# A change to a kernel

A Trainium2 kernel in Tile for eight cores. Each change is traced through the code before it is run; then its result is given, and at the end why.

## The inputs

From the reference program:

~~~python
D_MODEL = 1024
BATCH = 1
SEQ = 1024
DEPTH = 1
HEAD_DIM = 64
FOX_HEADS = 8
FOX_WIDTH = FOX_HEADS * HEAD_DIM
DIFF_HEADS = 4
DIFF_QK_DIM = 64
DIFF_V_DIM = 2 * DIFF_QK_DIM
DIFF_WIDTH = DIFF_HEADS * DIFF_V_DIM
MIX_WIDTH = FOX_WIDTH + DIFF_WIDTH
D_FF = ((8 * D_MODEL + 767) // 768) * 256
BLOCK_Q = 128
EPS = 1e-6
NEG_INF = -1e30
SPLIT_SIZES = (
    FOX_WIDTH,
    FOX_WIDTH,
    FOX_WIDTH,
    FOX_HEADS,
    2 * DIFF_HEADS * DIFF_QK_DIM,
    2 * DIFF_HEADS * DIFF_QK_DIM,
    DIFF_WIDTH,
)
IN_WIDTH = sum(SPLIT_SIZES)
MIX_WIDTH_2 = D_MODEL
POOL_WIDTH = MIX_WIDTH_2 // 2
POOL_WINDOWS = (2, 4, 8, 16)
N_POOL_GROUPS = len(POOL_WINDOWS)
POOL_GROUP = POOL_WIDTH // N_POOL_GROUPS
NA_WIDTH = MIX_WIDTH_2 - POOL_WIDTH
NA_HEAD_DIM = 64
NA_HEADS = NA_WIDTH // NA_HEAD_DIM
GRID_W = 64
WIN_ROWS = 8
WIN_COLS = 16
COL_BLOCK = 16
COL_BAND = 2 * WIN_COLS
N_COL_BLOCKS = GRID_W // COL_BLOCK
D_FF_2 = 4 * D_MODEL
IN_WIDTH_2 = POOL_WIDTH + 3 * NA_WIDTH
def setup_float32(seed=0):
    out = dict(first_inputs(seed))
    for name, value in second_inputs(seed + 1).items():
        if name != "x":
            out[name + "_2"] = value
    return out
def setup_float32(seed=0):
    import zlib
    import numpy as np
    out = dict(_drawn_inputs(seed))
    spreads = {}
    factors = {'lambda_k1': 3.017,
     'lambda_q2': 3.182,
     'diff_norm_g': 4.685,
     'ffn_norm_g': 4.048,
     'norm_mix_g_2': 4.786,
     'norm_mlp_g_2': 3.349,
     'final_g_2': 2.875}
    for name, (base, spread) in spreads.items():
        noise = np.random.default_rng([zlib.crc32(name.encode()), seed]).standard_normal(out[name].shape)
        drawn = base * np.exp(spread * noise) if base else spread * noise
        out[name] = __import__('jax').numpy.asarray(drawn.astype(out[name].dtype))
    for name, factor in factors.items():
        out[name] = (out[name] * factor).astype(out[name].dtype)
    return out
def setup_inputs():
    return {k: jnp.asarray(v).astype(jnp.bfloat16) for k, v in setup_float32(0).items()}
~~~

## The kernel

This version passes the check below. Parts that the changes do not touch are left out, as marked.

~~~python
import concourse.bass as bass
from concourse import mybir
from concourse.kernels.custom_comms.mesh import tile_mesh_allgather_device, tile_mesh_alltoall_device
F32 = mybir.dt.float32
BF = mybir.dt.bfloat16
FH = mybir.dt.float16
AF = mybir.ActivationFunctionType
ALU = mybir.AluOpType
AX = mybir.AxisListType
G = [list(range(8))]
C8 = ("core_a", "core_b", "hbm")
EPS = 1e-6
# ... lines 13 to 35 left out
def _body(tc, nc, ins, outs, cst, wts, big, wk, psp, tpp, drp):
    def after(b, a):
        tc.add_manual_dep(b.ins, a.ins.name, mybir.DependencyInfo(mybir.DependencyClass.NoSync, mybir.DependencyReason.DATA), reason="order")
# ... lines 39 to 43 left out
    class InOrder:
        def __init__(self, eng):
            self.eng, self.on, self.last = eng, True, None
        def order(self, on):
            self.on, self.last = on, None
        def __getattr__(self, name):
            f = getattr(self.eng, name)
            def g(*a, **k):
                r = f(*a, **k)
                if self.on:
                    if self.last is not None:
# ... lines 55 to 58 left out
    V, A, P, T, S = nc.vector, nc.scalar, nc.gpsimd, InOrder(nc.tensor), nc.sync
    V = InOrder(V)
    V.order(False)
    def ps():
        return psp.tile([128, 512], F32, name="ps")
    def tpb(dt=FH):
        return tpp.tile([128, 1024], dt, name="tp")
    def tpf():
# ... lines 67 to 77 stand in the diff
        eng.dma_start(out=t_[:], in_=ap.rearrange("(o n) -> o n", o=1).broadcast_to([128, n]))
        return t_
    x_d = ins["x"][0]
    xa = wts.tile([128, 8192], BF, name="xa")
    xs = [xa[:, t * 1024:(t + 1) * 1024] for t in range(8)]
    def load_x(ts_):
        for t in ts_:
            S.dma_start(out=xs[t], in_=x_d[t * 128:(t + 1) * 128, :])
    load_x(range(4))
    zw = cst.tile([128, 512], BF, name="zw")
    V.memset(zw[:], 0.0)
    def warm(n):
        p_ = ps()
        for _ in range(n):
            T.matmul(p_[:], lhsT=zw[:, 0:128], rhs=zw[:], start=True, stop=True)
    warm(5)
    ident = cst.tile([128, 128], BF, name="ident")
    identh = cst.tile([128, 128], FH, name="identh")
    identf = cst.tile([128, 128], F32, name="identf")
    onesb = cst.tile([128, 128], BF, name="onesb")
    onesf = cst.tile([128, 128], F32, name="onesf")
    epst = cst.tile([128, 1], F32, name="epst")
    P.memset(onesb[:], 1.0)
    P.affine_select(out=ident[:], in_=onesb[:], pattern=[[1, 128]], compare_op=ALU.is_equal, fill=0.0, base=0, channel_multiplier=-1)
    P.memset(onesf[:], 1.0)
    P.memset(epst[:], EPS)
    eps2 = cst.tile([128, 1], F32, name="eps2")
    P.memset(eps2[:], EPS * EPS)
    P.affine_select(out=identf[:], in_=onesf[:], pattern=[[1, 128]], compare_op=ALU.is_equal, fill=0.0, base=0, channel_multiplier=-1)
    g_mix = col("g_mix", ins["mix_norm_g"][0], 8)
    sp = S.partition_id()
    w_in = ins["w_in"][0].rearrange("(k p) n -> p k n", p=128)
    W0 = wts.tile([128, 3072], BF, name="W0")
    WA0 = W0[:, 0:2048].rearrange("p (k n) -> p k n", k=8)
    for o, c in ((0, 0), (64, 1544), (128, 512), (192, 2056)):
# ... lines 113 to 127 stand in the diff
    mhalf = cst.tile([128, 4], F32, name="mhalf")
    P.memset(mhalf[:], -0.5)
    trif = cst.tile([128, 128], F32, name="trif")
    P.affine_select(out=trif[:], in_=onesf[:], pattern=[[1, 128]], compare_op=ALU.is_ge, fill=0.0, base=0, channel_multiplier=-1)
    cmask = cst.tile([128, 128], BF, name="cmask")
    zb = cst.tile([128, 128], BF, name="zb")
    P.memset(zb[:], 0.0)
    P.affine_select(out=cmask[:], in_=zb[:], pattern=[[-1, 128]], compare_op=ALU.is_ge, fill=NEG, base=0, channel_multiplier=1)
# ... lines 136 to 141 left out
    P.tensor_copy(my[:], tab[:, bass.ds(pp, 1), :].rearrange("p a b -> p (a b)"))
    vp = V.partition_id()
    hT = big.tile([128, 8, 1024], BF, name="hT")
    junk = wk.tile([128, 1024], BF, name="junk", bufs=1)
    ss8 = cst.tile([128, 8], F32, name="ss8")
    r8 = cst.tile([128, 8], F32, name="r8")
    rb = big.tile([128, 1024], F32, name="rb")
    def rsq(a_, name):
        l = wk.tile([128, a_.shape[1]], F32, name=name + "l", bufs=2)
        r = wk.tile([128, a_.shape[1]], F32, name=name, bufs=2)
# ... lines 152 to 161 stand in the diff
        for k in range(8):
            T.transpose(pt[:, k * 128:(k + 1) * 128], xs[t][:, k * 128:(k + 1) * 128], ident[:])
        o_, i_ = hT[:, :, t * 128:(t + 1) * 128], pt[:].rearrange("p (k j) -> p k j", k=8)
        if t == 6:
            sq_(t)
            sq_(7)
            ac.append(A.copy(o_, i_))
        else:
            dv.append(V.tensor_copy(o_, i_))
            if t < 6:
                sq_(t)
    def sq_(t):
        ac.append(A.activation(out=junk[:], in_=xs[t], func=AF.Square, scale=1.0 / 32, accum_out=ss8[:, t:t + 1]))
    def rms(hf):
        c4 = slice(hf * 4, hf * 4 + 4)
        cs = slice(hf * 512, hf * 512 + 512)
        l = wk.tile([128, 4], F32, name="l8", bufs=2)
        ac.append(A.activation(out=l[:], in_=ss8[:, c4], func=AF.Ln, bias=epst[:, 0:1]))
        ac.append(A.activation(out=r8[:, c4], in_=l[:], func=AF.Exp, scale=-0.5))
        pb = ps()
        for j in range(4):
# ... lines 183 to 192 stand in the diff
    P.memset(Ekd[:], 0.0)
    P.memset(Ekd[:, :, 3:5], 64.0)
    P.memset(Ekd[:, :, 5:7], -64.0)
    Ekf = big.tile([128, 8, 8], FH, name="Ekf")
    P.tensor_copy(Ekf[:], Ekd[:])
    Ekn = big.tile([128, 8, 8], FH, name="Ekn")
# ... lines 199 to 202 left out
    V.tensor_scalar(Ekd[:, :, 0:2], pos[:], my[:, 0:1], 1.0 / 64, op0=ALU.mult, op1=ALU.mult)
    def k_extras(E, kT, lo):
        pt = tpb()
# ... lines 206 to 209 left out
    def proj_qk(hf, qk):
        cs = slice(hf * 512, hf * 512 + 512)
        for wo, (a, b), sc in (((0, (qf, qd), 0.125), (128, (kf, kd), 1.0))[qk],):
            p_ = ps()
            for k in range(8):
                T.matmul(p_[:], lhsT=WA[:, k, wo:wo + 128], rhs=hT[:, k, cs], start=(k == 0), stop=(k == 7))
        def evac():
            for o_, lo in ((b, 64), (a, 0)):
                dv.append(V.scalar_tensor_tensor(out=o_[lo:lo + 64, cs], in0=p_[lo:lo + 64, :], scalar=sc, in1=rb[lo:lo + 64, cs], op0=ALU.mult, op1=ALU.mult))
        return evac
    def proj_v(ts_):
        for t in ts_:
            p_ = ps()
# ... lines 223 to 242 left out
    dv.append(V.tensor_tensor(out=WV[:, :, 0:64], in0=WF[:], in1=g_mix[:].unsqueeze(2).broadcast_to([128, 8, 64]), op=ALU.mult))
    dv.append(V.tensor_tensor(out=WV[:, :, 192:193], in0=WL[:], in1=g_mix[:].unsqueeze(2), op=ALU.mult))
# ... lines 245 to 257 left out
    Wo = wts.tile([128, 8, 1024], BF, name="Wo")
    S.dma_start(out=Wo[:], in_=ins["w_out"][0].rearrange("(k p) n -> p k n", p=128))
    Wgu = wts.tile([128, 16 * 352], BF, name="Wgu")
    Wg = Wgu[:, 0:2816].rearrange("p (k n) -> p k n", k=8)
    Wu = Wgu[:, 2816:5632].rearrange("p (k n) -> p k n", k=8)
    S.dma_start(out=Wg, in_=ins["w_gate"][0].rearrange("(k p) n -> p k n", p=128))
    S.dma_start(out=Wu, in_=ins["w_up"][0].rearrange("(k p) n -> p k n", p=128))
    FT = (128, 128, 96)
    Wd = wts.tile([128, 3, 1024], BF, name="Wd")
    for i, n in enumerate(FT):
        S.dma_start(out=Wd[0:n, i, :], in_=ins["w_down"][0][i * 128:i * 128 + n, :])
    w_in2 = ins["w_in_2"][0].rearrange("(k p) n -> p k n", p=128)
    W2 = wts.tile([128, 8, 256], BF, name="W2")
    for o, c in ((0, 512), (64, 1024), (128, 1536), (192, 0)):
        S.dma_start(out=W2[:, :, o:o + 64], in_=w_in2[:, :, bass.ds(sp * 64 + c, 64)])
    Wo2 = wts.tile([128, 8, 1024], BF, name="Wo2")
    S.dma_start(out=Wo2[:], in_=ins["w_out_2"][0].rearrange("(k p) n -> p k n", p=128))
    Wp = wts.tile([128, 4, 128], BF, name="Wp")
    S.dma_start(out=Wp[:], in_=ins["w_pool_2"][0].rearrange("g c d -> c g d"))
    Wu2 = wts.tile([128, 8, 512], BF, name="Wu2")
# ... lines 278 to 290 stand in the diff
    gsq = cst.tile([128, 8, 128], BF, name="gsq")
# ... lines 292 to 297 stand in the diff
    for i in range(2):
        V.scalar_tensor_tensor(out=junk[:, 0:64], in0=lams[2 * i][:], scalar=1.0, in1=lams[2 * i + 1][:], op0=ALU.mult, op1=ALU.mult, accum_out=e12[:, i:i + 1])
    A.activation(out=e12[:], in_=e12[:], func=AF.Exp)
    nlam = cst.tile([128, 1], F32, name="nlam")
    V.tensor_tensor(out=nlam[:], in0=e12[:, 1:2], in1=e12[:, 0:1], op=ALU.subtract)
    V.tensor_scalar(nlam[:], nlam[:], -0.2, None, op0=ALU.add)
    def decay():
        az = wk.tile([128, 8], F32, name="az")
        V.scalar_tensor_tensor(out=az[:], in0=z[:], scalar=-1.0, in1=z[:], op0=ALU.mult, op1=ALU.max)
        A.activation(out=az[:], in_=az[:], func=AF.Exp, scale=-1.0)
        A.activation(out=az[:], in_=az[:], func=AF.Ln, bias=1.0)
        lf = wk.tile([128, 8], F32, name="lf")
        V.scalar_tensor_tensor(out=lf[:], in0=z[:], scalar=0.0, in1=az[:], op0=ALU.min, op1=ALU.subtract)
        inc = wk.tile([128, 8], F32, name="inc")
        V.tensor_tensor_scan(out=inc[:], data0=onesf[:, 0:8], data1=lf[:], initial=0.0, op0=ALU.mult, op1=ALU.add)
        V.tensor_tensor(out=inc[:], in0=inc[:], in1=lf[:], op=ALU.subtract)
        dec.append((lf, inc))
    def decay2():
        lf, inc = dec[0]
# ... lines 317 to 319 left out
        r1 = wk.tile([128, 8], F32, name="r1", bufs=1)
        A.activation(out=r1[:], in_=pc[:, 0:8], func=AF.Copy, scale=-1.0 / 64)
        P.tensor_copy(Ekf[:, :, 0], r1[:])
        P.tensor_tensor(out=r1[:], in0=r1[:], in1=Ekf[:, :, 0], op=ALU.subtract)
        P.tensor_copy(Ekf[:, :, 1], r1[:])
        P.tensor_tensor(out=r1[:], in0=r1[:], in1=Ekf[:, :, 1], op=ALU.subtract)
        P.tensor_copy(Ekf[:, :, 2], r1[:])
    dec = []
    class Unit:
        def __init__(self, t, kts, qT, kT, rows, lo, Eq, bias_qk, bias_kq, vap, dv, lcol, out_ap, add_max=False):
            self.__dict__.update(locals())
            self.qs = slice(t * 128, (t + 1) * 128)
            self.ch = [kts[i:i + 4] for i in range(0, len(kts), 4)]
        def scores(self):
# ... lines 334 to 336 left out
            for ci, c in enumerate(self.ch):
                p_ = ps()
# ... lines 339 to 365 left out
        def maxima(self):
            lo = self.lo
            pt = tpb(BF)
            T.transpose(pt[lo:lo + 8, 0:128], self.Eq[:, self.t, :], ident[:])
            self.i_max = V.tensor_scalar(self.qT[lo:lo + 8, self.qs], pt[lo:lo + 8, 0:128], 1.0 / 64, None, op0=ALU.mult).ins
        def probs(self):
            self.PT = wk.tile([128, 1024], FH, name="PT", bufs=3)
            for ci, c in enumerate(self.ch):
                p_ = ps()
# ... lines 375 to 382 left out
        def values(self):
# ... lines 384 to 388 left out
            rl = wk.tile([128, 1], F32, name="rl", bufs=4)
# ... lines 390 to 409 left out
    def new_Eq(name):
        Eq = big.tile([128, 8, 8], BF, name=name)
        P.memset(Eq[:], 0.0)
        P.memset(Eq[:, :, 0:3], 4096.0)
        return Eq
    def causal_qk(t):
# ... lines 416 to 422 stand in the diff
        qt = Qd[:]
        S.dma_start(out=qt.rearrange("(q f) -> q f", q=64), in_=zf[:])
        rp = ins["rpb_2"][0][0]
        S.dma_start(
            out=bass.AP(tensor=qt.tensor, offset=qt.offset + 2 * 96 + 1, ap=[[19 * 96 + 1, 64], [96, 15], [1, 31]]),
            in_=rp.unsqueeze(0).broadcast_to([64, 15, 31]),
        )
        TB = cst.tile([128, 18, 64], BF, name="TB")
        q3 = qt.rearrange("(q s f) -> q s f", q=64, f=96)
        for i in range(2):
            S.dma_start(out=TB[i * 64:(i + 1) * 64, :, :], in_=q3[:, 1 - i:19 - i, 16:80])
        c0 = cst.tile([128, 1], F32, name="c0")
        for i in range(2):
            P.iota(c0[i * 64:(i + 1) * 64, :], pattern=[[0, 1]], base=-8, channel_multiplier=1, allow_small_or_imprecise_dtypes=True)
# ... lines 437 to 443 left out
        P.tensor_tensor(out=ok[:], in0=ok[:], in1=kc[:], op=ALU.mult)
        ng = cst.tile([128, 64], F32, name="ng")
        P.tensor_scalar(ng[:], ok[:], 1.0, -NEG, op0=ALU.subtract, op1=ALU.mult)
        P.tensor_tensor(out=TB[:], in0=TB[:], in1=ok[:].unsqueeze(1).broadcast_to([128, 18, 64]), op=ALU.mult)
        P.tensor_tensor(out=TB[:], in0=TB[:], in1=ng[:].unsqueeze(1).broadcast_to([128, 18, 64]), op=ALU.add)
# ... lines 449 to 452 left out
        TI = cst.tile([128, 18, 64], BF, name="TI")
        P.tensor_tensor(out=TI[:], in0=TB[:], in1=rm[:].unsqueeze(2).broadcast_to([128, 18, 64]), op=ALU.add)
# ... lines 455 to 457 left out
        P.tensor_scalar(nh_[:, 0:1], my[:, 1:2], -1.0, None, op0=ALU.mult)
        b1 = cst.tile([128, 3, 128], F32, name="b1")
        P.tensor_scalar(b1[:], dd[:], nh_[:, 0:1], None, op0=ALU.is_ge)
        P.tensor_scalar(dd[:], dd[:], my[:, 1:2], None, op0=ALU.is_lt)
        BM = cst.tile([128, 3, 128], BF, name="BM")
        P.tensor_tensor(out=BM[:], in0=b1[:], in1=dd[:], op=ALU.mult)
        TF = cst.tile([128, 3, 128], F32, name="TF")
        for v, b_ in enumerate((512, 0, 896)):
            P.iota(TF[:, v, :], pattern=[[1, 128]], base=b_, channel_multiplier=0, allow_small_or_imprecise_dtypes=True)
# ... lines 467 to 474 stand in the diff
            P.tensor_tensor(out=SB[:, v, 1, :], in0=SB[:, v, 1, :], in1=ident[:], op=ALU.subtract)
        qn = big.tile([128, 1024], FH, name="qn")
        kn = big.tile([128, 1024], FH, name="kn")
        P.memset(qn[64:72, :], 64.0)
        vu = big.tile([128, 8, 129], FH, name="vu")
        P.memset(vu[:, :, 0:1], 1.0)
        Eqn = new_Eq("Eqn")
        return zf, TB, TI, SB, qn, kn, vu, Eqn
    sD = big.tile([128, 8, 128], FH, name="sD")
    sF = big.tile([128, 8, 64], FH, name="sF")
    Eqd, Eqf = new_Eq("Eqd"), new_Eq("Eqf")
    rD = big.tile([128, 8, 128], FH, name="rD")
    rF = big.tile([128, 8, 64], FH, name="rF")
    units = [Unit(t, list(range(t + 1)), qd, kd, slice(0, 128), 0, Eqd, causal_qk(t), causal_kq(t), lambda kt: vt[:, kt, 65:194], 128, 128, sD[:, t, :]) for t in range(8)]
# ... lines 489 to 491 left out
    mT = big.tile([128, 8, 128], FH, name="mT")
    x1T = rb[:].rearrange("p (k j) -> p k j", k=8)
    x2 = big.tile([128, 1024], F32, name="x2")
    x2T = x2[:].rearrange("p (k j) -> p k j", k=8)
    y = big.tile([128, 1024], F32, name="y")
    yT = y[:].rearrange("p (k j) -> p k j", k=8)
    own = big.tile([128, 4, 256], FH, name="own")
    on1 = cst.tile([128, 128], BF, name="on1")
    late.append(lambda: P.memset(on1[:], 1.0))
    def heads_T(r_, k0):
        pt = tpb()
        f_ = r_.rearrange("p a b -> p (a b)")
# ... lines 504 to 508 left out
    def out_proj(W, ks, base, out, tail=None):
        pp_ = [ps(), ps()]
        for hh in range(2):
            for f in range(4):
                ft = hh * 4 + f
                for i, k in enumerate(ks):
                    T.matmul(pp_[hh][:, f * 128:(f + 1) * 128], lhsT=W[:, k, ft * 128:(ft + 1) * 128], rhs=mT[:, k, :], start=(i == 0), stop=(i == 3))
        for f0, nf in ((0, 4), (4, 2), (6, 2)):
            o = (f0 % 4) * 128
            V.tensor_tensor(out=out[:, f0:f0 + nf, :], in0=pp_[f0 // 4][:, o:o + nf * 128].rearrange("p (a b) -> p a b", b=128), in1=base(f0, nf), op=ALU.add)
            if tail is not None:
                tail(f0, nf)
    def sq_sum(xT, accs):
        def go(f0, nf):
            sq = wk.tile([128, 512], BF, name="sq", bufs=2)
            A.activation(out=sq[:, 0:nf * 128], in_=xT[:, f0:f0 + nf, :].rearrange("p a b -> p (a b)"), func=AF.Square)
            for w, acc in accs:
# ... lines 526 to 541 stand in the diff
            for i in range(4):
                cc.wait_inc(cc.sems[i], inc, acquire=[parts[i]])
    def diff_a():
        rD4 = rD[:].rearrange("p (h c) d -> p h c d", c=2)
        P.tensor_scalar(df[:], rD4[:, :, 1, :], nlam[:, 0:1], None, op0=ALU.mult)
        P.tensor_tensor(out=df[:], in0=df[:], in1=rD4[:, :, 0, :], op=ALU.add)
    def diff_s():
        ss4 = wk.tile([128, 4], F32, name="ss4", bufs=1)
        for h in range(4):
            V.scalar_tensor_tensor(out=junk[:, 0:128], in0=df[:, h, :], scalar=1.0 / 128, in1=df[:, h, :], op0=ALU.mult, op1=ALU.mult, accum_out=ss4[:, h:h + 1])
        dec.append(rsq(ss4[:], "r4"))
    def diff_n():
        r4 = dec[-1]
        V.tensor_tensor(out=dn[:], in0=df[:], in1=r4[:].unsqueeze(2).broadcast_to([128, 4, 128]), op=ALU.mult)
    def diff_t():
        pt = tpb()
# ... lines 558 to 566 left out
    attend(units, {
# ... lines 568 to 572 left out
        7: [lambda: k_extras(Ekf, kf, 64)],
        12: [lambda: tile_mesh_alltoall_device(tc, rD[:], sD[:], replica_groups=G)],
        13: [diff_a],
        17: [lambda: V.order(True)],
    }, {17: [diff_s], 18: [diff_n], 19: [diff_t]}, {i: 1 + (i > 15) for i in range(10, 20)})
    tile_mesh_alltoall_device(tc, rF[:], sF[:], replica_groups=G)
# ... lines 579 to 675 stand in the diff
        for t in range(4 * h, 4 * h + 4):
            js = [j for j in (-1, 0, 1) if 0 <= t + j < 8]
            v = 1 if t == 0 else 2 if t == 7 else 0
            for i, j in enumerate(js):
                T.matmul(p_[:, (t % 4) * 64:(t % 4) * 64 + 64], lhsT=SB[:, v, j + 1, :], rhs=vu[:, t + j, 65:129], start=(i == 0), stop=(i == len(js) - 1))
        A.copy(sP[:, 4 * h:4 * h + 4, :], p_[:, 0:256].rearrange("p (a b) -> p a b", a=4))
    rP = rD[:].rearrange("p a b -> p (a b)")[:, 0:512].rearrange("p (a b) -> p a b", a=8)
    def pool_a():
        pt = tpb()
        rP2 = rP[:].rearrange("p a b -> p (a b)")
        for i in range(4):
            T.transpose(pt[:, i * 128:(i + 1) * 128], rP2[:, i * 128:(i + 1) * 128], identh[:])
        A.copy(pT[:].rearrange("p a b -> p (a b)"), pt[:, 0:512])
    def pool_b():
        p_ = ps()
        for i in range(4):
            T.matmul(p_[:, i * 128:(i + 1) * 128], lhsT=Wp[:, i, :], rhs=pT[:, i, :], start=True, stop=True)
        V.tensor_tensor(out=mT[:, 0:4, :], in0=p_[:].rearrange("p (a b) -> p a b", a=4), in1=psc[:].unsqueeze(2).broadcast_to([128, 4, 128]), op=ALU.mult)
    def pool_c():
        out_proj(Wo2, (0, 1, 2, 3), lambda f, n: yT[:, f:f + n, :], yT)
    pT = big.tile([128, 4, 128], FH, name="pT")
# ... lines 697 to 699 left out
    for t in range(8):
        tb = (TI if 2 <= t <= 5 else TB)[:].rearrange("p s f -> p (s f)")
        def bqk(c, t=t, tb=tb):
            s0 = (2 * (c[0] - t) + 8) * 64
            return 0, tb[:, s0:s0 + 128 * len(c)], 128 * len(c)
        def bkq(kt, t=t, tb=tb):
            s0 = (2 * (kt - t) + 8) * 64
# ... lines 707 to 712 stand in the diff
        9: [lambda: V.order(True), pool_a],
    }, {10: [pool_b]}, {10: 1, 11: 1})
    rN = rF[:]
    tile_mesh_alltoall_device(tc, rN[:], sN[:], replica_groups=G)
    pool_c()
# ... lines 718 to 729 stand in the diff
    P0 = (0, 0, 64)
    ob = [(hT[:].rearrange("p a b -> p (a b)") if c == 1 else Wo2f)[P0[c]:P0[c] + n, :].rearrange("p (a b) -> p a b", a=8) for c, (_, n) in enumerate(TK)]
# ... lines 732 to 788 stand in the diff
            for f in range(8):
                T.matmul(ss[p0:p0 + n, 0:1], lhsT=self.sq[:, f * n:(f + 1) * n], rhs=on1[:, 0:1], start=(f == 0), stop=(f == 7))
# ... lines 791 to 806 stand in the diff
        up(0, True)
# ... lines 808 to 821 stand in the diff
        cA.store()
        up(2, False)
# ... lines 824 to 835 stand in the diff
            inc = cc.remote_dma_broadcast_einops(ob[k.c], k.of, remote_sem=cc.sems[i], repeat="R p f -> S p R f")
        for i in range(2):
            cc.wait_inc(cc.sems[i], inc, acquire=[ob[1 + i]])
    cB.store()
    cC.store()
~~~

## The check

Each version is built for the chip and then run in the instruction-level simulator with its race detector on. The run must end, and the outputs must be finite and agree with the reference within bounds. A version can fail by a data race, a semaphore race, a deadlock, NaN or inf, wrong values, a read of memory that it has not written, or a refusal by the build. The simulator fills memory that was never written with NaN and refuses most reads of bytes that still belong to an earlier tile. Tile gives a tile its slot at its first write; tiles of one tag take their slots in the order in which the code first writes them, while other ready work may be reordered; a deadlock over slots is found when the kernel is built. The race detector takes semaphore waits and drains, with what follows from them, as order. Queue order serves between TensorE's matmuls and transposes, except in the row-tile case below; on another engine it does not order a compute instruction's write after an earlier compute instruction's read, whatever the distance. It also counts as data races, when nothing orders them, two engines on one PSUM bank and 32-partition quadrant, reads included; two matmuls from different row tiles of one tiling mode into one bank and quadrant; and two Pool instructions in which different Q7 cores both read or both write the same 16 partitions, the cores being counted from each operand's start partition. A wait on an engine's compute instruction covers its earlier compute instructions. Most reads of SBUF or PSUM bytes last written under another tensor's name are refused, padding included.

## Change 1, to the kernel above

~~~diff
--- before.py
+++ after.py
@@ -67,11 +67,11 @@
         return tpp.tile([128, 512], F32, name="tp")
     late, later = [], []
     A.preload_act_table_set("natural_log_exp_and_others")
-    def col(name, ap, k):
+    def col(name, ap, k, sc=1.0):
         t_ = cst.tile([128, k], BF, name=name)
         (S if late else A).dma_start(out=t_[:], in_=ap.rearrange("(k p) -> p k", p=128))
         f_ = cst.tile([128, k], F32, name=name + "f")
-        (late if name in ("g_mix", "g_ffn", "g_dif") else later).append(lambda: P.tensor_copy(f_[:], t_[:]))
+        (late if name in ("g_mix", "g_ffn", "g_dif") else later).append(lambda: P.tensor_scalar(f_[:], t_[:], sc, None, op0=ALU.mult))
         return f_
     def bcast(name, ap, n, eng=A):
         t_ = cst.tile([128, n], BF, name=name)
@@ -113,15 +113,17 @@
         S.dma_start(out=WA0[:, :, o:o + 64], in_=w_in[:, :, bass.ds(sp * 64 + c, 64)])
     load_x(range(4, 8))
     WF = wts.tile([128, 8, 64], BF, name="WF")
-    WD = wts.tile([128, 8, 128], BF, name="WD")
+    WAD = wts.tile([128, 3072], FH, name="WAD")
+    WD = WAD[:, 2048:3072].bitcast(BF).rearrange("p (k n) -> p k n", k=8)
     WL = wts.tile([128, 8, 1], BF, name="WL")
-    S.dma_start(out=WD[:], in_=w_in[:, :, bass.ds((sp // 2) * 128 + 2568, 128)])
+    S.dma_start(out=WD, in_=w_in[:, :, bass.ds((sp // 2) * 128 + 2568, 128)])
     S.dma_start(out=WF[:], in_=w_in[:, :, bass.ds(sp * 64 + 1024, 64)])
     S.dma_start(out=WL[:], in_=w_in[:, :, bass.ds(sp + 1536, 1)])
     bfg = bcast("bfg", ins["b_forget"][0], 1, S)
     lams = [bcast(n, ins[n][0], 64, S) for n in ("lambda_q1", "lambda_k1", "lambda_q2", "lambda_k2")]
-    WA = wts.tile([128, 8, 256], FH, name="WA")
-    WV = wts.tile([128, 8, 193], FH, name="WV")
+    WA = WAD[:, 0:2048].rearrange("p (k n) -> p k n", k=8)
+    WVf = wts.tile([128, 8 * 193], FH, name="WV")
+    WV = WVf[:].rearrange("p (k n) -> p k n", k=8)
     late.pop()()
     late.append(lambda: None)
     P.tensor_copy(identh[:], ident[:])
@@ -152,10 +154,6 @@
         A.activation(out=l[:], in_=a_, func=AF.Ln, bias=epst[:, 0:1])
         A.activation(out=r[:], in_=l[:], func=AF.Exp, scale=-0.5)
         return r
-    def pow_half(a_, n, name):
-        r = wk.tile([128, n], F32, name=name, bufs=4)
-        P.tensor_tensor(out=r[:], in0=a_, in1=mhalf[:, 0:n], op=ALU.pow)
-        return r
     dv, ac = [], []
     def xpose(t):
         pt = tpb(BF)
@@ -183,10 +181,11 @@
             t = hf * 4 + j
             T.matmul(pb[:, j * 128:(j + 1) * 128], lhsT=r8[:, t:t + 1].broadcast_to([128, 128]), rhs=identf[:], start=True, stop=True)
         ac.append(A.copy(rb[:, cs], pb[:]))
-    qf = big.tile([128, 1024], FH, name="qf")
-    kf = big.tile([128, 1024], FH, name="kf")
-    qd = big.tile([128, 1024], FH, name="qd")
-    kd = big.tile([128, 1024], FH, name="kd")
+    QK = big.tile([128, 4096], FH, name="QK")
+    qf = QK[:, 0:1024]
+    kf = QK[:, 1024:2048]
+    qd = QK[:, 2048:3072]
+    kd = QK[:, 3072:4096]
     vt = big.tile([128, 8, 194], FH, name="vt")
     z = big.tile([128, 8], F32, name="z")
     Ekd = big.tile([128, 8, 8], FH, name="Ekd")
@@ -278,13 +277,13 @@
     S.dma_start(out=Wu2[:], in_=ins["w_up_2"][0].rearrange("(k p) n -> p k n", p=128))
     Wd2 = wts.tile([128, 4, 1024], BF, name="Wd2")
     S.dma_start(out=Wd2[:], in_=ins["w_down_2"][0].rearrange("(k p) n -> p k n", p=128))
-    g_ffn = col("g_ffn", ins["ffn_norm_g"][0], 8)
+    g_ffn = col("g_ffn", ins["ffn_norm_g"][0], 8, 32.0)
     g_dif = col("g_dif", ins["diff_norm_g"][0], 1)
-    g_mix2 = col("g_mix2", ins["norm_mix_g_2"][0], 8)
-    g_mlp2 = col("g_mlp2", ins["norm_mlp_g_2"][0], 8)
+    g_mix2 = col("g_mix2", ins["norm_mix_g_2"][0], 8, 32.0)
+    g_mlp2 = col("g_mlp2", ins["norm_mlp_g_2"][0], 8, 32.0)
     psc = col("psc", ins["pool_scale_2"][0], 4)
     g_fin = col("g_fin", ins["final_norm_g"], 8)
-    gfin2 = col("gfin2", ins["final_g_2"], 8)
+    gfin2 = col("gfin2", ins["final_g_2"], 8, 32.0)
     gd8 = cst.tile([128, 1], F32, name="gd8")
     ggm = cst.tile([128, 8], F32, name="ggm")
     later.append(lambda: P.tensor_tensor(out=ggm[:], in0=g_fin[:], in1=g_mix2[:], op=ALU.mult))
@@ -292,6 +291,8 @@
     gs8 = cst.tile([128, 8], F32, name="gs8")
     later.append(lambda: P.tensor_tensor(out=gs8[:], in0=g_fin[:], in1=g_fin[:], op=ALU.mult))
     later.append(lambda: P.tensor_scalar(gs8[:], gs8[:], EPS, None, op0=ALU.add))
+    gf32 = cst.tile([128, 8], F32, name="gf32")
+    later.append(lambda: P.tensor_scalar(gf32[:], g_fin[:], 32.0, None, op0=ALU.mult))
     later.append(lambda: P.tensor_copy(gsq[:], gs8[:].unsqueeze(2).broadcast_to([128, 8, 128])))
     late.append(lambda: P.tensor_scalar(gd8[:], g_dif[:], 0.8, None, op0=ALU.mult))
     e12 = cst.tile([128, 2], F32, name="e12")
@@ -416,7 +417,7 @@
         return lambda c: ((t - c[0]) * 128, cmask[:], 128) if c[-1] == t else None
     def causal_kq(t):
         return lambda kt: cmask[:] if kt == t else None
-    def tables(ffn_last):
+    def tables():
         zf = cst.tile([64, 19 * 96], BF, name="zf")
         P.memset(zf[:], 0.0)
         Qd = drp.tile([64 * 19 * 96], BF, name="Qd")
@@ -467,8 +468,7 @@
         P.tensor_scalar(b1[:], TF[:], my[:, 1:2], 1024.0, op0=ALU.add, op1=ALU.min)
         P.tensor_scalar(TF[:], TF[:], my[:, 1:2], 0.0, op0=ALU.subtract, op1=ALU.max)
         P.tensor_tensor(out=TF[:], in0=b1[:], in1=TF[:], op=ALU.subtract)
-        with tc.issue_after(ffn_last):
-            V.reciprocal(TF[:], TF[:])
+        P.tensor_scalar(TF[:], TF[:], -1.0, None, op0=ALU.pow)
         SB = cst.tile([128, 3, 3, 128], FH, name="SB")
         for v in range(3):
             P.tensor_tensor(out=SB[:, v, :, :], in0=BM[:], in1=TF[:, v, :].unsqueeze(1).broadcast_to([128, 3, 128]), op=ALU.mult)
@@ -526,16 +526,19 @@
                 for f in range(nf):
                     T.matmul(acc[:, 0:128], lhsT=w(f0 + f), rhs=sq[:, f * 128:(f + 1) * 128], start=(f0 + f == 0), stop=(f0 + f == 7))
         return go
-    def rs_b(acc, bias, name):
-        l = wk.tile([128, 128], F32, name="rsl", bufs=1)
-        r = wk.tile([128, 128], F32, name=name, bufs=1)
-        A.activation(out=l[:], in_=acc, func=AF.Ln, scale=1.0 / 1024, bias=bias)
-        A.activation(out=r[:], in_=l[:], func=AF.Exp, scale=-0.5)
-        return r
-    def gather(xT, r, g, parts):
+    def rs_b(acc, bias, out):
+        return V.tensor_scalar(out, acc, bias, -0.5, op0=ALU.add, op1=ALU.pow)
+    def times_g(xT, xg, g, tail):
+        def go(f0, nf):
+            V.tensor_tensor(out=xg[:, f0:f0 + nf, :], in0=xT[:, f0:f0 + nf, :], in1=g[:, f0:f0 + nf].unsqueeze(2).broadcast_to([128, nf, 128]), op=ALU.mult)
+            tail(f0, nf)
+        return go
+    rT = cst.tile([128, 128], F32, name="rT")
+    def gather(xg, acc, parts):
+        rs_b(acc, 1024 * EPS, rT[:])
         warm(8)
-        for k in range(8):
-            V.scalar_tensor_tensor(out=own[:, k // 2, (k % 2) * 128:(k % 2) * 128 + 128], in0=xT[:, k, :], scalar=g[:, k:k + 1], in1=r[:], op0=ALU.mult, op1=ALU.mult)
+        for i in range(4):
+            V.tensor_tensor(out=own[:, i, :].rearrange("p (a b) -> p a b", a=2), in0=xg[:, 2 * i:2 * i + 2, :], in1=rT[:].unsqueeze(1).broadcast_to([128, 2, 128]), op=ALU.mult)
         with tc.collective(replica_groups=G, shared_outs=list(parts), sems=4) as cc:
             for i in range(4):
                 inc = cc.remote_dma_broadcast_einops(parts[i], own[:, i, :], remote_sem=cc.sems[i], repeat="R p f -> S p R f")
@@ -579,97 +582,171 @@
     diff_b()
     heads_T(rF[:], 0)
     acc = tpf()
-    out_proj(Wo, (0, 1, 2, 3), lambda f, n: x2T[:, f:f + n, :], x1T, sq_sum(x1T, [(lambda f: on1[:], acc)]))
+    out_proj(Wo, (0, 1, 2, 3), lambda f, n: x2T[:, f:f + n, :], x1T, times_g(x1T, yT, g_ffn, sq_sum(x1T, [(lambda f: on1[:], acc)])))
     hTf = hT[:].rearrange("p a b -> p (a b)")
     ag = [hTf.bitcast(FH)[:, i * 2048:(i + 1) * 2048].rearrange("p (a b) -> p a b", a=8) for i in range(4)]
-    r = rs_b(acc[:, 0:128], epst[:, 0:1], "rT")
     tc.keep_in_program_order(A.preload_act_table_set("silu_and_others"))
-    gather(x1T, r, g_ffn, ag)
-    V.order(False)
+    gather(yT, acc[:, 0:128], ag)
     dum = cst.tile([128, 1], F32, name="dum")
     anchor = P.tensor_copy(dum[:], own[:, 3, 255:256]).ins
     with tc.issue_after(anchor):
         for f in later:
             f()
-    def hrhs(parts, k, hf):
-        return parts[k // 2][:, hf * 4:hf * 4 + 4, (k % 2) * 128:(k % 2) * 128 + 128]
-    def htok(parts, k, t):
-        return parts[k // 2][:, t, (k % 2) * 128:(k % 2) * 128 + 128]
-    aT = W0[:, 0:3072].bitcast(FH).rearrange("p (i n) -> p i n", i=3)
-    for hf in range(2):
-        cs = slice(hf * 512, hf * 512 + 512)
-        acc = []
-        for i, n in enumerate(FT):
-            acc.append((i, n, Wg, ps()))
-            acc.append((i, n, Wu, ps()))
-        for kk in range(4) if hf == 0 else range(1):
-            for i, n, W, p_ in acc:
-                for k in range(kk * 2, kk * 2 + 2) if hf == 0 else range(8):
-                    T.matmul(p_[0:n, :], lhsT=W[:, k, i * 128:i * 128 + n], rhs=hrhs(ag, k, hf), start=(k == 0), stop=(k == 7))
-        for i, n in enumerate(FT):
-            sg = wk.tile([128, 512], FH, name="sg")
-            A.activation(out=sg[0:n, :], in_=acc[2 * i][3][0:n, :], func=AF.Silu)
-            ffn_last = V.tensor_tensor(out=aT[0:n, i, cs], in0=acc[2 * i + 1][3][0:n, :], in1=sg[0:n, :], op=ALU.mult).ins
+    TK = ((0, 64), (64, 48), (112, 16))
     CH = ((0, 512), (512, 384), (896, 128))
     def chunks(ap):
         return [ap[:, 8 * o:8 * (o + n)].rearrange("p (a b) -> p a b", a=8) for o, n in CH]
-    CHF = ((0, 4), (4, 3), (7, 1))
-    def down_T(sends, recvs, go):
-        with tc.collective(replica_groups=G, shared_outs=list(recvs), sems=3) as cc:
-            for c, (f0, nf) in enumerate(CHF):
-                for hf in range(2):
-                    for f in range(nf):
-                        p_ = ps()
-                        for i, n in enumerate(FT):
-                            T.matmul(p_[:], lhsT=Wd[0:n, i, (f0 + f) * 128:(f0 + f + 1) * 128], rhs=aT[0:n, i, hf * 512:hf * 512 + 512], start=(i == 0), stop=(i == 2))
-                        (V.tensor_copy if f % 2 else A.copy)(sends[c][:, hf * 4:hf * 4 + 4, f * 128:(f + 1) * 128], p_[:].rearrange("p (s j) -> p s j", s=4))
-                inc = cc.remote_dma_broadcast_einops(recvs[c], sends[c], remote_sem=cc.sems[c], rearrange="R p S f -> S p R f")
-            for c in range(3):
-                cc.wait_inc(cc.sems[c], inc, acquire=[recvs[c]])
-        def sums(c):
-            n_ = CHF[c][1] * 128
+    def v3(a, n):
+        return a.rearrange("p (a b) -> p a b", b=n)
+    def up_mm(c, pieces, ws, act):
+        t0, n = TK[c]
+        w = CH[c][1]
+        acc = [[ps() for _ in g] for g in ws]
+        def mm(gi, k):
+            for (m, lh), p_ in zip(ws[gi], acc[gi]):
+                for kk in k:
+                    T.matmul(p_[0:m, 0:w], lhsT=lh(kk), rhs=ag[kk // 2][:, :, (kk % 2) * 128 + t0:(kk % 2) * 128 + t0 + n], start=(kk == 0), stop=(kk == 7))
+        if pieces:
+            for i in range(4):
+                for gi in range(len(ws)):
+                    mm(gi, (2 * i, 2 * i + 1))
+            for gi in range(len(ws)):
+                act(gi, acc[gi])
+        else:
+            for gi in range(len(ws)):
+                mm(gi, range(8))
+                act(gi, acc[gi])
+    def down_mm(c, snd, nk, lh, rhs, hook=None, only_act=0):
+        t0, n = TK[c]
+        w = CH[c][1]
+        for f in range(8):
             p_ = ps()
+            for i in range(nk):
+                T.matmul(p_[:, 0:w], lhsT=lh(i, f), rhs=rhs(i, c), start=(i == 0), stop=(i == nk - 1))
+            (V.tensor_copy if f % 2 and f >= only_act else A.copy)(snd[c][:, :, f * n:(f + 1) * n], p_[:, 0:w].rearrange("p (s j) -> p s j", s=8))
+            if hook is not None:
+                hook(f)
+    class Chunk:
+        def __init__(self, c, rcv, idt):
+            self.c, self.rcv, self.idt = c, rcv[c], idt
+            self.t0, self.n = TK[c]
+            self.o, self.w = CH[c]
+            self.ts = slice(self.t0, self.t0 + self.n)
+        def sum_V(self, i):
+            if i == 0:
+                self.sm = wk.tile([128, 512], F32, name="x4", bufs=1)
+            q = self.w // 4
+            V.tensor_reduce(out=self.sm[:, i * q:i * q + q], in_=self.rcv[:, :, i * q:i * q + q].rearrange("p r f -> p f r"), axis=AX.X, op=ALU.add)
+        def sum_T(self):
+            self.sm = ps()
             for r_ in range(8):
-                T.matmul(p_[:, 0:n_], lhsT=identh[:], rhs=recvs[c][:, r_, :], start=(r_ == 0), stop=(r_ == 7))
-            return p_
-        def adds(c, p_):
-            f0, nf = CHF[c]
-            V.tensor_tensor(out=x2T[:, f0:f0 + nf, :], in0=p_[:, 0:nf * 128].rearrange("p (a b) -> p a b", b=128), in1=x1T[:, f0:f0 + nf, :], op=ALU.add)
-            go(f0, nf)
-        p0 = sums(0)
-        p1 = sums(1)
-        adds(0, p0)
-        p2 = sums(2)
-        adds(1, p1)
-        adds(2, p2)
-    tc.keep_in_program_order(A.preload_act_table_set("natural_log_exp_and_others"))
+                T.matmul(self.sm[:, 0:self.w], lhsT=self.idt[:], rhs=self.rcv[:, r_, :], start=(r_ == 0), stop=(r_ == 7))
+        def add(self, resid, out, xg, g):
+            w, n = self.w, self.n
+            V.tensor_tensor(out=out, in0=v3(self.sm[:, 0:w], n), in1=resid[:, :, self.ts], op=ALU.add)
+            self.sq = wk.tile([128, 512], BF, name="sq", bufs=2)
+            A.activation(out=v3(self.sq[:, 0:w], n), in_=out, func=AF.Square)
+            V.tensor_tensor(out=xg, in0=out, in1=g[:].unsqueeze(2).broadcast_to([128, 8, n]), op=ALU.mult)
+    aT = W0[:, 0:3072].bitcast(FH).rearrange("p (i n) -> p i n", i=3)
     snd_h = chunks(Wo[:].rearrange("p a b -> p (a b)").bitcast(FH))
     rcv_h = chunks(xa[:].bitcast(FH))
-    a1, ag1 = tpf(), tpf()
-    down_T(snd_h, rcv_h, sq_sum(x2T, [(lambda f: gsq[:, f, :], ag1), (lambda f: on1[:], a1)]))
-    r12 = rs_b(ag1[:, 0:128], eps2[:, 0:1], "rT")
-    gather(x2T, r12, ggm, ag)
-    r1 = rs_b(a1[:, 0:128], epst[:, 0:1], "r1T")
-    for k in range(8):
-        V.scalar_tensor_tensor(out=yT[:, k, :], in0=x2T[:, k, :], scalar=g_fin[:, k:k + 1], in1=r1[:], op0=ALU.mult, op1=ALU.mult)
-    with tc.issue_after(anchor):
-        zf, TB, TI, SB, qn, kn, vu, Eqn = tables(ffn_last)
+    ag2 = [QK[:].rearrange("p (a b) -> p a b", a=8), WAD[:].rearrange("p (a b) -> p a b", a=8), WVf[:, 0:1024].rearrange("p (a b) -> p a b", a=8)]
+    ownf = own[:].rearrange("p a b -> p (a b)")
+    r1T = cst.tile([128, 128], F32, name="r1T")
+    def ffn_up(c, pieces, hook=None):
+        o, w = CH[c]
+        def act(i, acc):
+            n = FT[i]
+            sg = wk.tile([128, 512], FH, name="sg")
+            A.activation(out=sg[0:n, 0:w], in_=acc[0][0:n, 0:w], func=AF.Silu)
+            V.tensor_tensor(out=aT[0:n, i, o:o + w], in0=acc[1][0:n, 0:w], in1=sg[0:n, 0:w], op=ALU.mult)
+            if hook is not None:
+                hook(i)
+        up_mm(c, pieces, [[(n, lambda k, i=i, n=n, W=W: W[:, k, i * 128:i * 128 + n]) for W in (Wg, Wu)] for i, n in enumerate(FT)], act)
+    def ffn_down(c, hook=None, only_act=0):
+        down_mm(c, snd_h, 3, lambda i, f: Wd[0:FT[i], i, f * 128:(f + 1) * 128], lambda i, c: aT[0:FT[i], i, CH[c][0]:CH[c][0] + CH[c][1]], hook, only_act)
+    class Chunk1(Chunk):
+        def add1(self):
+            self.xg = v3(y[:, self.o:self.o + self.w], self.n)
+            self.add(x1T, x2T[:, :, self.ts], self.xg, ggm)
+        def stats(self):
+            n = self.n
+            acc = tpf()
+            for f in range(8):
+                T.matmul(acc[:, 0:n], lhsT=gsq[:, f, :], rhs=self.sq[:, f * n:(f + 1) * n], start=(f == 0), stop=(f == 7))
+            for f in range(8):
+                T.matmul(acc[:, 256:256 + n], lhsT=on1[:], rhs=self.sq[:, f * n:(f + 1) * n], start=(f == 0), stop=(f == 7))
+            rs_b(acc[:, 0:n], 1024 * EPS * EPS, rT[:, 0:n])
+            self.own = ownf[:, self.o:self.o + self.w]
+            V.tensor_tensor(out=v3(self.own, n), in0=self.xg, in1=rT[:, 0:n].unsqueeze(1).broadcast_to([128, 8, n]), op=ALU.mult)
+            rs_b(acc[:, 256:256 + n], 1024 * EPS, r1T[:, self.ts])
+        def proj_qk(self):
+            n, w, ag_ = self.n, self.w, ag2[self.c]
+            p_ = ps()
+            for k in range(8):
+                T.matmul(p_[:, 0:w], lhsT=W2[:, k, 0:128], rhs=ag_[:, :, k * n:(k + 1) * n], start=(k == 0), stop=(k == 7))
+            V.tensor_scalar(v3(qn[0:64, :], 128)[:, :, self.ts], v3(p_[0:64, 0:w], n), 0.125, None, op0=ALU.mult)
+            A.copy(v3(kn[0:64, :], 128)[:, :, self.ts], v3(p_[64:128, 0:w], n))
+        def proj_vu(self):
+            n, w, ag_ = self.n, self.w, ag2[self.c]
+            p_ = ps()
+            for k in range(8):
+                T.matmul(p_[:, 0:w], lhsT=W2[:, k, 128:256], rhs=ag_[:, :, k * n:(k + 1) * n], start=(k == 0), stop=(k == 7))
+            A.copy(mT[:, :, self.ts], v3(p_[:, 0:w], n))
+    cA, cB, cC = [Chunk1(c, rcv_h, identh) for c in range(3)]
+    with tc.collective(replica_groups=G, shared_outs=rcv_h + [ag2[0]], sems=4) as cc:
+        def rs(c):
+            return cc.remote_dma_broadcast_einops(rcv_h[c], snd_h[c], remote_sem=cc.sems[c], rearrange="R p S f -> S p R f")
+        ffn_up(0, True)
+        with tc.issue_after(anchor):
+            zf, TB, TI, SB, qn, kn, vu, Eqn = tables()
+        ffn_down(0)
+        inc = rs(0)
+        cc.wait_inc(cc.sems[0], inc, acquire=[rcv_h[0]])
+        ffn_up(1, False, lambda i: [cA.sum_V(j) for j in ((0,), (1, 2), (3,))[i]])
+        cA.add1()
+        def hk(f):
+            if f == 3:
+                cA.stats()
+                cA.inc = cc.remote_dma_broadcast_einops(ag2[0], cA.own, remote_sem=cc.sems[3], repeat="R p f -> S p R f")
+        ffn_down(1, hk, 4)
+        inc = rs(1)
+        cc.wait_inc(cc.sems[3], cA.inc, acquire=[ag2[0]])
+        cc.wait_inc(cc.sems[1], inc, acquire=[rcv_h[1]])
+        ffn_up(2, False)
+        tc.keep_in_program_order(A.preload_act_table_set("natural_log_exp_and_others"))
+        ffn_down(2)
+        inc = rs(2)
+        cB.sum_T()
+        cB.add1()
+        cA.proj_qk()
+        cB.stats()
+        cc.wait_inc(cc.sems[2], inc, acquire=[rcv_h[2]])
     k_extras(Ekn, kn, 64)
-    pq = [ps(), ps()]
-    pv = [ps(), ps()]
-    for i in range(4):
-        for hf in range(2):
-            for k in (2 * i, 2 * i + 1):
-                T.matmul(pq[hf][:], lhsT=W2[:, k, 0:128], rhs=hrhs(ag, k, hf), start=(k == 0), stop=(k == 7))
+    with tc.collective(replica_groups=G, shared_outs=ag2[1:3], sems=2) as cc:
+        cB.inc = cc.remote_dma_broadcast_einops(ag2[1], cB.own, remote_sem=cc.sems[0], repeat="R p f -> S p R f")
+        cC.sum_T()
+        cC.add1()
+        cA.proj_vu()
+        cC.stats()
+        cC.inc = cc.remote_dma_broadcast_einops(ag2[2], cC.own, remote_sem=cc.sems[1], repeat="R p f -> S p R f")
+        cc.wait_inc(cc.sems[0], cB.inc, acquire=[ag2[1]])
+        cc.wait_inc(cc.sems[1], cC.inc, acquire=[ag2[2]])
+    for hh in range(2):
+        fs = slice(hh * 4, hh * 4 + 4)
+        P.tensor_tensor(out=yT[:, fs, :], in0=x2T[:, fs, :], in1=gf32[:, fs].unsqueeze(2).broadcast_to([128, 4, 128]), op=ALU.mult)
+        P.tensor_tensor(out=yT[:, fs, :], in0=yT[:, fs, :], in1=r1T[:].unsqueeze(1).broadcast_to([128, 4, 128]), op=ALU.mult)
+    cB.proj_qk()
+    cB.proj_vu()
+    cC.proj_qk()
+    cC.proj_vu()
+    V.order(False)
+    def vu_T():
+        pt = tpb()
         for t in range(8):
-            for k in (2 * i, 2 * i + 1):
-                T.matmul(pv[t // 4][:, (t % 4) * 128:(t % 4) * 128 + 128], lhsT=htok(ag, k, t), rhs=W2[:, k, 128:256], start=(k == 0 and t % 4 == 0), stop=(k == 7 and t % 4 == 3))
-    for hf in range(2):
-        cs = slice(hf * 512, hf * 512 + 512)
-        V.tensor_scalar(qn[0:64, cs], pq[hf][0:64, :], 0.125, None, op0=ALU.mult)
-        A.copy(kn[0:64, cs], pq[hf][64:128, :])
-    V.tensor_copy(vu[:, 0:4, 1:129], pv[0][:].rearrange("p (a b) -> p a b", a=4))
-    A.copy(vu[:, 4:8, 1:129], pv[1][:].rearrange("p (a b) -> p a b", a=4))
+            T.transpose(pt[:, t * 128:(t + 1) * 128], mT[:, t, :], identh[:])
+        V.tensor_copy(vu[:, 0:4, 1:129], v3(pt[:, 0:512], 128))
+        A.copy(vu[:, 4:8, 1:129], v3(pt[:, 512:1024], 128))
     sP = sD[:].rearrange("p a b -> p (a b)")[:, 0:512].rearrange("p (a b) -> p a b", a=8)
     def pooling(h):
         p_ = ps()
@@ -707,6 +784,7 @@
             return tb[:, s0:s0 + 128]
         nu.append(Unit(t, list(range(*KT[t])), qn, kn, slice(0, 72), 64, Eqn, bqk, bkq, lambda kt: vu[:, kt, 0:65], 64, 0, sN[:, t, :], True))
     attend(nu, {
+        1: [vu_T],
         2: [lambda: pooling(0)],
         3: [lambda: pooling(1)],
         4: [lambda: tile_mesh_alltoall_device(tc, rP[:], sP[:], replica_groups=G)],
@@ -718,12 +796,9 @@
     heads_T(rN[:], 4)
     acc = tpf()
     x3T = x1T
-    out_proj(Wo2, (4, 5, 6, 7), lambda f, n: yT[:, f:f + n, :], x3T, sq_sum(x3T, [(lambda f: on1[:], acc)]))
-    r = rs_b(acc[:, 0:128], epst[:, 0:1], "rT")
-    gather(x3T, r, g_mlp2, ag)
-    V.order(False)
+    out_proj(Wo2, (4, 5, 6, 7), lambda f, n: yT[:, f:f + n, :], x3T, times_g(x3T, x2T, g_mlp2, sq_sum(x3T, [(lambda f: on1[:], acc)])))
+    gather(x2T, acc[:, 0:128], ag)
     aT2 = Wgu[:, 0:4096].rearrange("p (i n) -> p i n", i=4)
-    TK = ((0, 64), (64, 48), (112, 16))
     snd_b = chunks(Wo[:].rearrange("p a b -> p (a b)"))
     rcv_b = chunks(xa[:])
     Wo2f = Wo2[:].rearrange("p a b -> p (a b)")
@@ -732,57 +807,22 @@
     of = [y[:, 0:512].bitcast(BF), y[:, 512:1024].bitcast(BF), y[:, 0:512].bitcast(BF)]
     o_d = outs[0][0].rearrange("(r p) f -> p r f", p=128)
     def up(c, pieces, hook=None):
-        t0, n = TK[c]
         o, w = CH[c]
-        acc = [ps() for _ in range(4)]
-        def rhs(k):
-            return ag[k // 2][:, :, (k % 2) * 128 + t0:(k % 2) * 128 + t0 + n]
-        def act(i):
+        def act(i, acc):
             rl = wk.tile([128, 512], BF, name="sg")
-            A.activation(out=rl[:, 0:w], in_=acc[i][:, 0:w], func=AF.Relu)
-            V.tensor_tensor(out=aT2[:, i, o:o + w], in0=acc[i][:, 0:w], in1=rl[:, 0:w], op=ALU.mult)
-        if pieces:
-            for kk in range(4):
-                for i in range(4):
-                    for k in range(kk * 2, kk * 2 + 2):
-                        T.matmul(acc[i][:, 0:w], lhsT=Wu2[:, k, i * 128:(i + 1) * 128], rhs=rhs(k), start=(k == 0), stop=(k == 7))
-            for i in range(4):
-                act(i)
-        else:
-            for i in range(4):
-                for k in range(8):
-                    T.matmul(acc[i][:, 0:w], lhsT=Wu2[:, k, i * 128:(i + 1) * 128], rhs=rhs(k), start=(k == 0), stop=(k == 7))
-                act(i)
-                if hook is not None:
-                    hook(i)
-    def down(c, hook=None):
-        t0, n = TK[c]
-        o, w = CH[c]
-        for f in range(8):
-            p_ = ps()
-            for i in range(4):
-                T.matmul(p_[:, 0:w], lhsT=Wd2[:, i, f * 128:(f + 1) * 128], rhs=aT2[:, i, o:o + w], start=(i == 0), stop=(i == 3))
-            (V.tensor_copy if f % 2 else A.copy)(snd_b[c][:, :, f * n:(f + 1) * n], p_[:, 0:w].rearrange("p (s j) -> p s j", s=8))
+            A.activation(out=rl[:, 0:w], in_=acc[0][:, 0:w], func=AF.Relu)
+            V.tensor_tensor(out=aT2[:, i, o:o + w], in0=acc[0][:, 0:w], in1=rl[:, 0:w], op=ALU.mult)
             if hook is not None:
-                hook(f)
-    class Chunk:
-        def __init__(self, c):
-            self.c = c
-            self.t0, self.n = TK[c]
-            self.w = CH[c][1]
-            self.x4 = wk.tile([128, 512], F32, name="x4", bufs=1)
-        def sum_T(self):
-            self.sm = ps()
-            for r_ in range(8):
-                T.matmul(self.sm[:, 0:self.w], lhsT=ident[:], rhs=rcv_b[self.c][:, r_, :], start=(r_ == 0), stop=(r_ == 7))
-        def add(self):
-            w, n = self.w, self.n
-            v3 = lambda a: a.rearrange("p (a b) -> p a b", b=n)
-            V.tensor_tensor(out=v3(self.x4[:, 0:w]), in0=v3(self.sm[:, 0:w]), in1=x3T[:, :, self.t0:self.t0 + n], op=ALU.add)
-            self.sq = wk.tile([128, 512], BF, name="sq", bufs=2)
-            A.activation(out=self.sq[:, 0:w], in_=self.x4[:, 0:w], func=AF.Square)
+                hook(i)
+        up_mm(c, pieces, [[(128, lambda k, i=i: Wu2[:, k, i * 128:(i + 1) * 128])] for i in range(4)], act)
+    def down(c, hook=None, only_act=0):
+        down_mm(c, snd_b, 4, lambda i, f: Wd2[:, i, f * 128:(f + 1) * 128], lambda i, c: aT2[:, i, CH[c][0]:CH[c][0] + CH[c][1]], hook, only_act)
+    class Chunk2(Chunk):
+        def add2(self):
+            if not hasattr(self, "x4"):
+                self.x4 = wk.tile([128, 512], F32, name="x4", bufs=1)
             self.xg = wk.tile([128, 512], BF, name="xg", bufs=1)
-            V.tensor_tensor(out=v3(self.xg[:, 0:w]), in0=v3(self.x4[:, 0:w]), in1=gfin2[:].unsqueeze(2).broadcast_to([128, 8, n]), op=ALU.mult)
+            self.add(x3T, v3(self.x4[:, 0:self.w], self.n), v3(self.xg[:, 0:self.w], self.n), gfin2)
         def flip(self):
             n, p0 = self.n, P0[self.c]
             ss = tpf()
@@ -791,16 +831,14 @@
             self.pt = tpb(BF)
             for f in range(8):
                 T.transpose(self.pt[p0:p0 + n, f * 128:(f + 1) * 128], self.xg[:, f * n:(f + 1) * n], ident[:])
-            l = wk.tile([128, 1], F32, name="l4", bufs=2)
             r = wk.tile([128, 1], F32, name="r5", bufs=2)
-            A.activation(out=l[p0:p0 + n, :], in_=ss[p0:p0 + n, 0:1], func=AF.Ln, scale=1.0 / 1024, bias=epst[p0:p0 + n, 0:1])
-            A.activation(out=r[p0:p0 + n, :], in_=l[p0:p0 + n, :], func=AF.Exp, scale=-0.5)
+            rs_b(ss[p0:p0 + n, 0:1], 1024 * EPS, r[p0:p0 + n, :])
             self.of = of[self.c][p0:p0 + n, :]
             V.tensor_scalar(self.of[:, 0:512], self.pt[p0:p0 + n, 0:512], r[p0:p0 + n, 0:1], None, op0=ALU.mult)
             A.activation(out=self.of[:, 512:1024], in_=self.pt[p0:p0 + n, 512:1024], func=AF.Copy, scale=r[p0:p0 + n, 0:1])
         def store(self):
             S.dma_start(out=o_d[self.t0:self.t0 + self.n, :, :], in_=ob[self.c])
-    cA, cB, cC = [Chunk(c) for c in range(3)]
+    cA, cB, cC = [Chunk2(c, rcv_b, ident) for c in range(3)]
     with tc.collective(replica_groups=G, shared_outs=rcv_b + ob[0:1], sems=4) as cc:
         def rs(c):
             return cc.remote_dma_broadcast_einops(rcv_b[c], snd_b[c], remote_sem=cc.sems[c], rearrange="R p S f -> S p R f")
@@ -808,14 +846,14 @@
         down(0)
         inc = rs(0)
         cc.wait_inc(cc.sems[0], inc, acquire=[rcv_b[0]])
-        up(1, False)
-        cA.sum_T()
-        cA.add()
+        up(1, False, lambda i: [cA.sum_V(j) for j in ((), (), (0,), (1, 2, 3))[i]])
+        cA.x4 = cA.sm
+        cA.add2()
         def hk(f):
-            if f == 4:
+            if f == 6:
                 cA.flip()
                 cA.inc = cc.remote_dma_broadcast_einops(ob[0], cA.of, remote_sem=cc.sems[3], repeat="R p f -> S p R f")
-        down(1, hk)
+        down(1, hk, 6)
         inc = rs(1)
         cc.wait_inc(cc.sems[3], cA.inc, acquire=[ob[0]])
         cc.wait_inc(cc.sems[1], inc, acquire=[rcv_b[1]])
@@ -824,12 +862,12 @@
         down(2)
         inc = rs(2)
         cB.sum_T()
-        cB.add()
+        cB.add2()
         warm(2)
         cc.wait_inc(cc.sems[2], inc, acquire=[rcv_b[2]])
     cB.flip()
     cC.sum_T()
-    cC.add()
+    cC.add2()
     cC.flip()
     with tc.collective(replica_groups=G, shared_outs=ob[1:3], sems=2) as cc:
         for i, k in enumerate((cB, cC)):
~~~

### Trace

1. Hunks in order.
 - `col` gains a factor `sc`.
 - `WD` and `WA` become parts of one FH tile `WAD`; `WV` becomes a view of `WVf`.
 - `pow_half` goes; `qf,kf,qd,kd` become quarters of `QK`.
 - Four gains get 32.0; `gf32` is added; `tables()` loses its argument and its V reciprocal.
 - `rs_b` becomes one V add/pow; `times_g`, `rT` and a new `gather` appear.
 - FFN 1 becomes three token chunks with `Chunk1`, landing in `ag2`, with two collectives (sems 4 and 2).
 - `vu_T` enters `attend` at key 1; MLP 2 uses the shared helpers and `sum_V`.

2. Norm arithmetic. The old factor was (S/1024+EPS)^-0.5. The new one is (S+1024·EPS)^-0.5, which is the old one over 32. Is 32 restored exactly once each time? `g_ffn`, `g_mlp2` and `gfin2` carry 32. `ggm` is `g_fin*g_mix2`, with 32 from `g_mix2`; `g_fin` carries none, so `gsq` is unchanged. Its bias is `1024 * EPS * EPS`, matching `eps2`. The final-norm residual uses `gf32` = 32·g_fin with `r1T`. Each has one factor.

3. Writers of the gains. `gf32` is appended to `later` after the `g_fin` entry, and `for f in later` runs before the FFN, whose end first reads `gf32`. The old `pow_half` has no printed caller; the lines left out cannot settle more.

4. Aliased weights. `WAD` has 3072 FH columns: WA 0:2048 and WD 2048:3072, two-byte in either dtype, so the bytes equal the two old tiles. `ag2[0]` is 8×512=4096 of QK, `ag2[1]` 8×384=3072 of WAD, `ag2[2]` 8×128=1024 of the 1544 in `WVf`. Could a peer's write land while QK is still read? QK's readers are the first `attend`, before `out_proj`; the buffers are listed in `shared_outs`, which order the arrival after earlier accessors. WA and WV are read only by the projections, and WD only by the scaling that writes WV. The names stay those of the same tiles, so no foreign-name read appears.

5. `times_g` and `y`. Each tail call writes `yT[:, f0:f0+nf]` for (0,4),(4,2),(6,2), so all eight blocks exist before `gather(yT, ...)`. `own[:, i, :]` as two blocks of 128 takes xg blocks 2i and 2i+1; i=3 takes 6 and 7. `rb` and `x2` keep their names.

6. FFN up. Chunk 0 has n=64, w=512; chunk 1 n=48, w=384; chunk 2 n=16, w=128. The `rhs` is `ag[kk//2][:, :, (kk%2)*128+t0 : +n]`, eight sources by n, total w. At kk=7, chunk 2: part 3, columns 240 to 256, in bounds. The six accumulators equal the old six `ps()`. `aT[0:n, i, o:o+w]` tiles 0:512, 512:896, 896:1024.

7. FFN down. `snd[c][:, :, f*n:(f+1)*n]` at f=7 ends at 512, 384, 128, the chunk widths. The sum over `r` leaves feature f by token j, and `v3(sm, n)` meets `resid[:, :, ts]`. The layouts agree.

8. `sum_V`. The hook ((0,),(1,2),(3,)) writes all four quarters of `x4`, q=128, before `cA.add1()`. MLP 2 uses ((),(),(0,),(1,2,3)), also complete. The output is F32, so accumulation is not narrow. Does the single `x4` slot deadlock? In MLP 2 `cA.x4 = cA.sm` reuses the tile in place; its last readers, Square and the xg multiply, come before `cB.add2` writes the next. It frees.

9. `stats`. Two groups share one bank: columns 0:n, then 256:256+n. The second `start` clears bits on the bank; the Trainium skill's PSUM page says the bits are cleared and the data kept, and group one has already ended. The two `rs_b` reads take one PSUM input each. `sq` has two buffers: cA's is read in its `stats` before cC writes. `rT` and `r1T` are single tiles, with token pieces 0:64, 64:112, 112:128 covering `r1T`.

10. Semaphores. In the first collective sems 0, 1, 2 serve `rs(c)` and sem 3 serves `cA.own`; each has one increment source kind and one wait. `inc` is reassigned by `rs(1)` and `rs(2)` before their waits; `cA.inc` is separate. The second uses 0 for cB and 1 for cC. Each `sum_T` stands after its wait: cB after sem 1, cC after sem 2. `cB.proj_qk` follows both second waits.

11. Waiting cycle? `ffn_up(1)` waits through V on chunk 0 data, but that send needs only `ffn_down(0)`, already issued on every core. `hk` at f=3 sends cA while `only_act=4` keeps V out of f=0..3; no evacuation before the hook depends on the wait for cA. V in order through FFN 1 follows program order. No V instruction appears in the printed part of `tables()`. The chain runs forward.

12. `tables` now precedes `cA.proj_qk`, so `qn`, `kn` exist. The pow on Pool takes TF, at least 1 after clipping, all SBUF. The yT products on Pool run over all 128 partitions with the same start, so each core keeps its slice.

13. `vu` now comes through `mT`. `proj_vu` writes `mT[:, :, ts]` for three pieces, covering 128 tokens of eight sources. `vu_T` transposes eight FH blocks, 8×128×2 = 2 KiB, one bank, into `vu[:, 0:4]` and `vu[:, 4:8]`. Is `vu` read sooner? `pooling(0)` is key 2. The values step of unit 0 lies in the left-out body of `attend`; keys up to 11 for eight units indicate that values lag scores, so key 1 precedes. The later `pool_b` and `heads_T` writes to `mT` follow those transposes.

14. Space: `rT`, `r1T` at 512 B each plus `gf32` are added; `rsl`, `rT`, `r1T` of `wk` go. No growth.

15. Weighed: no certain fault. The riskiest new access is the first values read of `vu`, closed by `1: [vu_T]` given the lag; next is peers writing into QK, closed by `shared_outs=rcv_h + [ag2[0]]`. The forecast is that the version runs to the end with right values.

Verdict before the run: it passes the check (chance of passing: 75 in 100).

### Result

The version was refused by the build.

~~~text
AssertionError: tensor_scalar on nc.gpsimd: op0=pow and op1=bypass must each be one of bypass, add, subtract, mult, max, min, is_equal, is_gt, is_ge, is_le, is_lt, the Pool engine's TENSOR_SCALAR op set (neuron-cc: NCC_IXCG966 "Instruction engine check failed (Pool)"; a bit-vector op pair is a Vector-engine-only form there, NCC_IBIR766). not_equal and the bit-vector ops run on nc.vector.tensor_scalar; divide, pow, mod and abs_max on neither engine's tensor_scalar
~~~

## Why change 1 failed

Another version passed the same check. Against the failing version (the hunks that bear on the fault; 4 others are left out):

~~~diff
--- before.py
+++ after.py
@@ -468,7 +470,8 @@
         P.tensor_scalar(b1[:], TF[:], my[:, 1:2], 1024.0, op0=ALU.add, op1=ALU.min)
         P.tensor_scalar(TF[:], TF[:], my[:, 1:2], 0.0, op0=ALU.subtract, op1=ALU.max)
         P.tensor_tensor(out=TF[:], in0=b1[:], in1=TF[:], op=ALU.subtract)
-        P.tensor_scalar(TF[:], TF[:], -1.0, None, op0=ALU.pow)
+        P.memset(c0[:], -1.0)
+        P.tensor_tensor(out=TF[:], in0=TF[:], in1=c0[:].unsqueeze(2).broadcast_to([128, 3, 128]), op=ALU.pow)
         SB = cst.tile([128, 3, 3, 128], FH, name="SB")
         for v in range(3):
             P.tensor_tensor(out=SB[:, v, :, :], in0=BM[:], in1=TF[:, v, :].unsqueeze(1).broadcast_to([128, 3, 128]), op=ALU.mult)
@@ -526,8 +529,15 @@
                 for f in range(nf):
                     T.matmul(acc[:, 0:128], lhsT=w(f0 + f), rhs=sq[:, f * 128:(f + 1) * 128], start=(f0 + f == 0), stop=(f0 + f == 7))
         return go
-    def rs_b(acc, bias, out):
-        return V.tensor_scalar(out, acc, bias, -0.5, op0=ALU.add, op1=ALU.pow)
+    def rs_b(acc, bias, out, p0=0):
+        l = wk.tile([128, 128], F32, name="rsl", bufs=1)
+        lo, (n, w) = p0, out.shape
+        l_ = l[lo:lo + n, 0:w]
+        A.activation(out=l_, in_=acc, func=AF.Ln, bias=bias[lo:lo + n, 0:1])
+        A.activation(out=out, in_=l_, func=AF.Exp, scale=-0.5)
+    def rs_p(acc, bias, out):
+        V.tensor_scalar(out, acc, bias, None, op0=ALU.add)
+        P.tensor_tensor(out=out, in0=out, in1=mhalf[:, 0:1].broadcast_to(list(out.shape)), op=ALU.pow)
     def times_g(xT, xg, g, tail):
         def go(f0, nf):
             V.tensor_tensor(out=xg[:, f0:f0 + nf, :], in0=xT[:, f0:f0 + nf, :], in1=g[:, f0:f0 + nf].unsqueeze(2).broadcast_to([128, nf, 128]), op=ALU.mult)
~~~

The assertion names `op0=pow and op1=bypass` on `nc.gpsimd`. The only printed line with that form is the new `P.tensor_scalar(TF[:], TF[:], -1.0, None, op0=ALU.pow)` in `tables()`: its second scalar is `None`, so `op1` is bypass. The change put it there in place of `V.reciprocal(TF[:], TF[:])`.

The deciding rule comes from the message: Pool's `tensor_scalar` takes bypass, add, subtract, mult, max, min and listed comparisons, and pow is on neither engine's `tensor_scalar`. Values, shapes and memory play no part.

By the message's last clause, the new `rs_b`, `V.tensor_scalar(out, acc, bias, -0.5, op0=ALU.add, op1=ALU.pow)`, breaks the same rule. `gather` calls it before `tables()` in code order, yet the message names Pool. Why the Vector form did not stop the build first is not shown, and its own refusal is not run.

The repair fills `c0` with -1.0 and uses `P.tensor_tensor(... op=ALU.pow)`, a different instruction that computes the same reciprocal. `rs_b` goes back to Ln and Exp on ScalarE, and `rs_p` does the add on V and the pow through Pool's `tensor_tensor`. No `tensor_scalar` in the shown hunks keeps pow, so the refusal is cured rather than silenced.

On a chip. The build refuses this version, so no program exists and nothing reaches a chip.

The trace in hindsight. Step 12 went wrong: "The pow on Pool takes TF, at least 1 after clipping, all SBUF". It tested the value range and the memory, and assumed that an ALU op legal somewhere is legal in every instruction of an engine. Step 1 likewise called `rs_b` "one V add/pow"; step 2 checked only its factor of 32 and its bias, and step 9 only its PSUM inputs.

The printed diff held a strong hint. The deleted `pow_half` spelled pow as `P.tensor_tensor(out=r[:], in0=a_, in1=mhalf[:, 0:n], op=ALU.pow)` with a constant tile filled by memset, an awkward form for a constant exponent. The old kernel inverted TF with `V.reciprocal` and took its norm roots with Ln and Exp. No printed passing line used pow in `tensor_scalar`.

Step 11 was also false in saying that no evacuation before the hook depends on the wait for cA. The matmuls of `ffn_down(1)` read the `aT` products for i = 1 and 2, and V, kept in order, issues those behind `cA.sum_V(0)`, which reads `rcv_h[0]`; in code order the Square in `cA.add1()` also stands on A ahead of the A copies for f = 0 to 3. No cycle follows, since chunk 0's send needs only `ffn_down(0)`.

To carry over. When a change moves an ALU op to another instruction form, check the pair of op and instruction against that engine's op set: pow here is accepted by Pool's `tensor_tensor` and refused in `tensor_scalar`.
